# A change to a kernel

A Trainium2 kernel in Tile. Each change is traced through the code before it is run; then its result is given, and at the end why.

## The inputs

From the reference program:

~~~python
D_MODEL = 2048
BATCH = 1
SEQ = 256
DEPTH = 2
N_MIXERS = 2
N_S5_LAYERS = (DEPTH + N_MIXERS - 1) // N_MIXERS
N_ATTN_LAYERS = DEPTH // N_MIXERS
S5_GROUP = 16
S5_GROUPS = D_MODEL // S5_GROUP
S5_STATE = 64
S5_DIRS = 2
S5_DT_MIN = 1e-3
S5_DT_MAX = 1e-1
HEAD_DIM = 64
N_Q_HEADS = D_MODEL // HEAD_DIM
N_KV_HEADS = 4
GQA_GROUP = N_Q_HEADS // N_KV_HEADS
WINDOW = 128
BLOCK = 128
ROPE_THETA = 10000.0
D_FF = 4 * D_MODEL
NORM_EPS = 1e-6
NEG_INF = -1e30
kernel_name = "hybrid_s5_swa_sqrelu_encoder"
~~~

The reference program's inputs, by name, type and shape:

~~~text
x: float32 [1, 256, 2048]
positions: int32 [1, 256]
s5_norm: float32 [1, 2048]
s5_a_re: float32 [1, 2, 128, 64]
s5_a_im: float32 [1, 2, 128, 64]
s5_log_step: float32 [1, 2, 128]
s5_b_re: float32 [1, 2, 128, 64, 16]
s5_b_im: float32 [1, 2, 128, 64, 16]
s5_c_re: float32 [1, 2, 128, 16, 64]
s5_c_im: float32 [1, 2, 128, 16, 64]
s5_d: float32 [1, 2048]
s5_w_glu_a: float32 [1, 2048, 2048]
s5_w_glu_b: float32 [1, 2048, 2048]
attn_norm: float32 [1, 2048]
attn_w_qkv: float32 [1, 2048, 2560]
attn_q_gain: float32 [1, 64]
attn_k_gain: float32 [1, 64]
attn_sink: float32 [1, 32]
attn_w_o: float32 [1, 2048, 2048]
mlp_norm: float32 [2, 2048]
mlp_w_up: float32 [2, 2048, 8192]
mlp_w_down: float32 [2, 8192, 2048]
~~~

## The kernel

This version passes the check below. Parts that the changes do not touch are left out, as marked.

~~~python
import math
from contextlib import ExitStack
import numpy as np
import concourse.bass as bass
import concourse.tile as tile
from concourse import mybir
from concourse.masks import make_identity
F32 = mybir.dt.float32
F32R = mybir.dt.float32r
I32 = mybir.dt.int32
AF = mybir.ActivationFunctionType
ALU = mybir.AluOpType
AX = mybir.AxisListType
P = 128
D = 2048
L = 256
FF = 8192
G = 128
T = 4
NC = L // T
KT = D // P
EPS = 1e-6
KQ = ((1, 2, 3, 0), (0, 1, 2, 3))
NEG = -1e30
HS = ((0, 5, 6, 7, 12, 13, 14, 15, 16), (1, 9, 10, 11, 19, 20, 21, 22, 23))
class Arena:
    def __init__(self, pool, bounds):
        self.pool, self.live = pool, {}
        self.slots = [[lo, hi, None, None] for lo, hi in zip(bounds, bounds[1:])]
    def get(self, name, shape, dtype=F32, top=False, at=None, lo=0):
        size = -(-int(np.prod(shape)) // 32) * 32
        kind = F32R if dtype == F32R else F32
        fits = []
        for s in self.slots:
            regs = sorted(r for r in self.live.values() if s[0] <= r[0] < s[1])
            if regs and s[2] != kind:
                continue
            end = max(s[0], lo)
            for a, b in regs + [(s[1], s[1])]:
                if at is not None:
                    if end <= at and at + size <= a:
                        fits.append((s, at))
                elif a - end >= size:
                    fits.append((s, a - size if top else end))
                end = max(end, b)
        assert fits and name not in self.live, (name, size, at, self.live)
        s, at = fits[-1 if top else 0]
        if s[2] != kind:
            tag = "slot%d" % s[0]
            s[2], s[3] = kind, self.pool.tile([P, s[1] - s[0]], kind, name=tag, tag=tag)
        self.live[name] = (at, at + size)
        at -= s[0]
        v = s[3][:, at:at + int(np.prod(shape))]
        if dtype != kind:
            v = v.bitcast(dtype)
        if len(shape) > 1:
            ax = "abcdef"[:len(shape)]
            v = v.rearrange("p (%s) -> p %s" % (" ".join(ax), " ".join(ax)), **dict(zip(ax, shape)))
        return v
    def free(self, *names):
        for n in names:
            for k in [k for k in self.live if k == n or k.startswith(n + "#")]:
                del self.live[k]
    def ring(self, name, n, shape, dtype=F32, at=None, lo=0):
        size = -(-int(np.prod(shape)) // 32) * 32
        return Ring([self.get("%s#%d" % (name, i), shape, dtype, at=None if at is None else at + i * size, lo=lo)
                     for i in range(n)])
class Ring:
    def __init__(self, tiles):
        self.tiles, self.i = tiles, -1
    def next(self):
        self.i = (self.i + 1) % len(self.tiles)
        return self.tiles[self.i]
class Scope:
    def __init__(self, ar, name, bufs, lo=0):
        self.ar, self.name, self.bufs, self.rings, self.lo = ar, name, bufs, {}, lo
    def reserve(self, name, n, dtype=F32, bufs=None):
        if name not in self.rings:
            self.rings[name] = self.ar.ring(self.name + "." + name, bufs or self.bufs, [n],
                                            F32R if dtype == F32R else F32, lo=self.lo)
    def tile(self, shape, dtype, name, bufs=None):
        n = int(np.prod(shape[1:]))
        self.reserve(name, n, dtype, bufs)
        t = self.rings[name].next()[:, :n]
        if dtype not in (F32, F32R):
            t = t.bitcast(dtype)
        if len(shape) > 2:
            ax = "abcdef"[:len(shape) - 1]
            t = t.rearrange("p (%s) -> p %s" % (" ".join(ax), " ".join(ax)), **dict(zip(ax, shape[1:])))
        return t
    def close(self):
        for n in self.rings:
            self.ar.free(self.name + "." + n)
def interleave(main, *others):
    others = [[g, r, 0.0] for g, r in others]
    for _ in main:
        for o in list(others):
            o[2] += o[1]
            while o[2] >= 1:
                o[2] -= 1
                if next(o[0], o) is o:
                    others.remove(o)
                    break
    for o in others:
        for _ in o[0]:
            pass
def later(g, n):
    for _ in range(n):
        yield
    yield from g
def drain(g):
    for _ in g:
        pass
class Kernel:
    def __init__(self, ctx, tc, d):
        self.ctx, self.tc, self.nc, self.d = ctx, tc, tc.nc, d
        nc = tc.nc
        self.const = ctx.enter_context(tc.tile_pool(name="const", bufs=1))
        self.ps = ctx.enter_context(tc.tile_pool(name="ps", bufs=8, space=bass.MemoryType.PSUM))
        self.dram = ctx.enter_context(tc.tile_pool(name="dram", bufs=8, space=bass.MemoryType.DRAM))
        self.small = ctx.enter_context(tc.tile_pool(name="small", bufs=2))
        self.ident = self.const.tile([P, P], F32, name="ident")
        make_identity(nc, self.ident)
        self.ones = self.const.tile([P, P], F32, name="ones")
        nc.vector.memset(self.ones, 1.0)
        self.ar = Arena(self.const, [0, 7168, 13312, 15360, 19456, 23552, 31744, 39936, 44032, 48128, 49664, 52224])
    def bank(self):
        return self.ps.tile([P, 512], F32, name="bank")
    def rsqrt_steps(self, y, v, n):
        e = self.nc.vector
        hv = self.small.tile([P, n], F32, name="rs_h")
        t = self.small.tile([P, n], F32, name="rs_t")
        e.tensor_scalar(y.bitcast(I32), v.bitcast(I32), -0.5, 1597463007.0, op0=ALU.mult, op1=ALU.add)
        e.tensor_scalar_mul(hv, v, -0.5)
        for _ in range(3):
# ... lines 136 to 143 left out
    def rsqrt(self, y, v, n):
        drain(self.rsqrt_steps(y, v, n))
    def exp_steps(self, out, x, n, pool):
        v = self.nc.vector
        k = pool.tile([P, n], F32, name="ex_k")
        r = pool.tile([P, n], F32, name="ex_r")
        e = pool.tile([P, n], I32, name="ex_e")
        xc = pool.tile([P, n], F32, name="ex_x")
# ... lines 152 to 171 left out
    def sincos_steps(self, s, c, x, n, pool):
        nc, v = self.nc, self.nc.vector
        k = pool.tile([P, n], F32, name="sc_k")
        r = pool.tile([P, n], F32, name="sc_r")
        h = pool.tile([P, n], F32, name="sc_h")
# ... lines 177 to 198 left out
    def sincos(self, *a):
        drain(self.sincos_steps(*a))
    def cmul(self, e, o, a, b, t):
        e.tensor_mul(t[0], a[0], b[0])
        e.tensor_mul(t[1], a[1], b[1])
        e.tensor_sub(o[0], t[0], t[1])
        e.tensor_mul(t[0], a[0], b[1])
        e.tensor_mul(t[1], a[1], b[0])
        e.tensor_add(o[1], t[0], t[1])
    def s5_setup(self):
        nc, d, ar = self.nc, self.d, self.ar
# ... lines 210 to 219 left out
        self.msk = ar.get("msk", [16], at=48128)
        self.dcol = ar.get("dcol", [32], at=48160)
        nc.scalar.dma_start(self.msk, d["dmask"])
        nc.scalar.dma_start(self.dcol, d["dcol"])
        self.u = [ar.get("u%d" % h, [32, 2, NC], at=(39936, 19456)[h]) for h in range(2)]
        self.tab = ar.get("tab", [3, T, G], at=44032)
        self.ta = ar.get("ta", [2, G, 10], at=49664)
        self.lsc = ar.get("lsc", [3, G], at=48320)
        u2 = [ar.get("u2%d" % h, [32, 2, T * 16], at=(15360, 27648)[h]) for h in range(2)]
        sq = ar.get("sq", [64, 16], at=14336)
        tp = Scope(ar, "st", 1, 45952)
        tb = Scope(ar, "sb", 1, 23552)
        rstd = self.small.tile([P, T], F32, name="rstd")
        def norm():
            ss = tp.tile([P, 2, T], F32, name="ss")
            for h in range(2):
                for t in range(T):
                    a.activation(sq[:, :32], xc[:, h, :, t, :], AF.Square, accum_out=ss[:, h, t:t + 1])
                yield
            sps = self.bank()
            for h in range(2):
                pe.matmul(sps[:, :T], lhsT=dd, rhs=ss[:, h], start=(h == 0), stop=(h == 1))
            ms = tp.tile([P, T], F32, name="ms")
            v.tensor_scalar(ms, sps[:, :T], 1.0 / D, EPS, op0=ALU.mult, op1=ALU.add)
            for h in range(2):
                gb = gn[:, h].rearrange("p (g o c) -> p g o c", g=32, o=1).broadcast_to([P, 32, T, 16])
                g.tensor_mul(xc[:, h], xc[:, h], gb)
            self.ms = ms
        def scale(h):
            for t in range(T):
                xb = xc[:, h, :, t, :].rearrange("p g (o c) -> p g o c", o=1).broadcast_to([P, 32, 2, 16])
                o = u2[h].rearrange("p g x (t c) -> p g x t c", t=T)[:, :, :, t, :]
                a.mul(o, xb, rstd[:, t:t + 1])
                yield
        def utrans(h):
            for i in range(0, 32, 4):
                yield
                b = self.bank()
                for j in range(4):
                    pe.transpose(b[:, j * P:(j + 1) * P], u2[h][:, i + j].rearrange("p x c -> p (x c)"), self.ident)
                a.copy(self.u[h][:, i:i + 4].rearrange("p g r c -> p (g r c)"), b)
        def u_scale():
            with self.tc.issue_after(self.evac.ins):
                drain(scale(1))
            ar.free("xc")
        def u_trans(h):
            drain(utrans(h))
            ar.free("u2%d" % h)
        def tables():
            are, aim, lst = prm[:, 0], prm[:, 1], prm[:, 2]
            step, mag, xr, xi, sn, cs = (tp.tile([P, G], F32, name=n) for n in ("step", "mag", "xr", "xi", "sn", "cs"))
            lam = self.lam = tb.tile([P, 2, 5, G], F32, name="lam")
            t2 = self.t2 = tb.tile([P, 2, 5, G], F32, name="t2")
# ... lines 273 to 282 left out
        def powers():
            lam, t2 = self.lam, self.t2
            for o, x, n in ((2, 1, 1), (3, 1, 2)):
                ov, av = lam[:, :, o:o + n], lam[:, :, x:x + n]
                br, bi = (lam[:, i:i + 1, x + n - 1:x + n].broadcast_to([P, 2, n, G]) for i in range(2))
                tv = t2[:, :, 0:n]
                v.tensor_mul(ov, av, br)
                v.tensor_mul(tv, av, bi)
                v.tensor_sub(ov[:, 0], ov[:, 0], tv[:, 1])
                v.tensor_add(ov[:, 1], ov[:, 1], tv[:, 0])
            H = P // 2
            tab = self.tab
            for lo in (0, H):
                s = slice(lo, lo + H)
                lr = lam[s, 0, 0:T] if lo else lam[s, 0, 0:T][:, ::-1]
                li = lam[s, 1, 0:T] if lo else lam[s, 1, 0:T][:, ::-1]
                a.copy(tab[s, 1], lr)
                v.scalar_tensor_tensor(tab[s, 0], lr, -1.0, li, op0=ALU.mult, op1=ALU.subtract)
                v.tensor_sub(tab[s, 2], li, lr)
            a.copy(self.lsc[:, 0], lam[:, 0, 4])
            a.mul(self.lsc[:, 1], lam[:, 1, 4], -1.0)
            a.copy(self.lsc[:, 2], lam[:, 1, 4])
        interleave(tables(), (later(norm(), 12), 0.5))
        drain(self.rsqrt_steps(rstd, self.ms, T))
        drain(scale(0))
        with self.tc.issue_after(self.rs.ins):
            powers()
        ar.free("sq", "gn", "dd")
        def out_tables():
            H = P // 2
# ... lines 313 to 315 left out
            den, nr = (tp.tile([P, G], F32, name=n) for n in ("step", "mag"))
            f = tb.tile([P, 2, G], F32, name="f")
# ... lines 318 to 332 left out
            fl = tb.tile([P, 2, 5, G], F32, name="fl")
            fb = [f[:, i:i + 1].broadcast_to([P, 5, G]) for i in range(2)]
            self.cmul(g, (fl[:, 0], fl[:, 1]), (lam[:, 0], lam[:, 1]), fb, (t2[:, 0], t2[:, 1]))
            yield
            ta = self.ta
            for dr in range(2):
                s = slice(dr * H, (dr + 1) * H)
                fr, fi = (fl[s, i] if dr == 0 else fl[s, i, ::-1] for i in range(2))
                for k, x, src, sg in ((0, 0, fr, 1.0), (0, 1, fi, -1.0), (1, 0, fi, -1.0), (1, 1, fr, -1.0)):
                    o = ta[x * H:(x + 1) * H, k, :, dr * 5:dr * 5 + 5].rearrange("p g s -> p s g")
                    a.mul(o, src, sg)
                    yield
        self.u_trans = u_trans
        return out_tables, u_scale, (tp, tb)
    def s5_a(self, h):
        nc, d = self.nc, self.d
        v, g, a, pe = nc.vector, nc.gpsimd, nc.scalar, nc.tensor
        H = P // 2
        e = v if h == 0 else g
        u, tab = self.u[h], self.tab
        def statein(b, pin):
            for i in range(0, 8, 4):
                bk = self.bank()
                for j in range(4):
                    gl = b * 8 + i + j
                    for ri in range(2):
                        for dr in range(2):
                            uu = u[:, gl // 2, gl % 2, :] if dr == 0 else u[:, gl // 2, gl % 2, ::-1]
                            c = (4 * ri + j) * NC
                            pe.matmul(bk[dr * H:(dr + 1) * H, c:c + NC],
                                      lhsT=pin[:, i + j, ri, dr * H:(dr + 1) * H], rhs=uu, start=True, stop=True)
                o = self.st[h][:, :, :, b * 8 + i:b * 8 + i + 4].rearrange("p k r g -> p r g k")
                self.evac = a.copy(o, bk.rearrange("p (r g k) -> p r g k", r=2, g=4))
        prev = None
        for b in range(8):
            g0 = h * 64 + b * 8
            bc = self.r_bca.next()
            nc.sync.dma_start(bc, d["bca"][h * 8 + b])
            bs = self.r_bs.next()
            e.tensor_add(bs, bc[:, 0], bc[:, 1])
            q = self.r_q.next()
            for k, src in ((0, bc[:, 1]), (1, bs), (2, bc[:, 0])):
                tb = tab[:, k, :, g0:g0 + 8].rearrange("p t (g o) -> p g t o", o=1).broadcast_to([P, 8, T, 16])
                sb = src.rearrange("p g (o c) -> p g o c", o=1).broadcast_to([P, 8, T, 16])
                e.tensor_mul(q[:, :, k], tb, sb)
                yield
            pin = self.r_pin.next()
            for i in range(0, 8, 2):
                bk = self.bank()
                for j in range(2):
                    qf = q[:, i + j].rearrange("p k t c -> p (k t c)")
                    for ri in range(2):
                        pe.transpose(bk[:, (2 * j + ri) * P:(2 * j + ri + 1) * P], qf[:, ri * H:ri * H + P], self.ident)
                po = pin[:, i:i + 2].rearrange("p g r c -> p (g r c)")
                if h == 0 and i == 6:
                    v.tensor_copy(po, bk)
                else:
                    self.evac = a.copy(po, bk)
                yield
            if prev is not None:
                if b == 1:
                    self.u_trans(h)
                    self.st.append(self.ar.get("st%d" % h, [NC, 2, 64], at=(31744, 23552)[h]))
                statein(*prev)
                yield
            prev = (b, pin)
        statein(*prev)
        yield
    def s5_lambda(self):
        self.lb = self.bank()[:, :384].rearrange("p (k g) -> p k g", k=3)
        self.nc.scalar.copy(self.lb, self.lsc)
    def s5_scan(self, h, after=None):
        v = self.nc.vector
        st, y = self.st[h], self.y[h]
        lb = self.lb[:, :, h * 64:(h + 1) * 64]
        lr, li = lb[:, 0:1].broadcast_to([P, 2, 64]), lb[:, 1:3]
        x = self.bank()[:, :128].rearrange("p (r g) -> p r g", r=2)
        for k in range(1, NC):
            with self.tc.issue_after(after.ins) if after and k == 1 else ExitStack():
                v.tensor_mul(x, lr, st[:, k - 1])
                v.tensor_mul(y, li, st[:, k - 1, ::-1])
            v.tensor_add(x, x, st[:, k])
            self.scanned = v.tensor_add(st[:, k], x, y)
            yield
    def s5_expand_steps(self, e, h, b, at):
        nc, d = self.nc, self.d
        g0 = h * 64 + b * 8
        bc = (self.r_bcv if e is nc.vector else self.r_bc).next()
        nc.sync.dma_start(bc, d["cp"][h * 8 + b])
        E = self.ex[h, b] = self.ar.get("E%d%d" % (h, b), [8, 10, 16], at=at)
        w = self.wt[e is nc.gpsimd]
        for dr in range(2):
            o = E[:, :, 5 * dr:5 * dr + 5, :]
            yield
            for k, dst in ((0, o), (1, w)):
                tb = self.ta[:, k, g0:g0 + 8, dr * 5:dr * 5 + 5].rearrange("p g (s o) -> p g s o", o=1).broadcast_to([P, 8, 5, 16])
                cb = bc[:, k, :, dr, :].rearrange("p g (o c) -> p g o c", o=1).broadcast_to([P, 8, 5, 16])
                e.tensor_mul(dst, tb, cb)
            e.tensor_add(o, o, w)
    def s5_expand(self, *a):
        drain(self.s5_expand_steps(*a))
    def s5_kern(self, h, b):
        nc, d = self.nc, self.d
        g = nc.gpsimd
        u = h * 8 + b
        bp = self.r_bp.next()
        nc.sync.dma_start(bp, d["bp"][u])
        E = self.ex[h, b]
        bk = self.bank()
        for j in range(8):
            q, c = j % 4, j // 4 * 160
            nc.tensor.matmul(bk[q * 32:(q + 1) * 32, c:c + 160], lhsT=bp[:, j],
                             rhs=E[:, j].rearrange("p s c -> p (s c)"), start=True, stop=True)
        md = self.r_md.next()
        mb = self.msk.rearrange("p (o c) -> p o c", o=1).broadcast_to([P, 2, 16])
        db = self.dcol[:, u * 2:u * 2 + 2].rearrange("p (g o) -> p g o", o=1).broadcast_to([P, 2, 16])
        g.tensor_mul(md, mb, db)
        kk = self.r_kk.next()
        nc.scalar.copy(kk[:, :, 48:208], bk[:, :320].rearrange("p (g c) -> p g c", g=2))
        if (h, b // 2) not in self.scr:
            self.scr[h, b // 2] = self.dram.tile([32, 4, 2, 512], F32, name="scr")
        scr = self.scr[h, b // 2]
        def finish():
            g.tensor_add(kk[:, :, 48:64], kk[:, :, 48:64], md)
            for q in range(4):
                nc.sync.dma_start(scr[:, q, b % 2], kk[q * 32:(q + 1) * 32].rearrange("p g c -> p (g c)"))
        return finish
    def s5_gather(self, h, m, at):
        tp = self.tp[h, m] = self.ar.get("tp%d%d" % (h, m), [16, 64], at=at)
        scr = self.scr[h, m].rearrange("p q x (s c) -> p (q x s) c", c=256)
        for dr in range(2):
            for s in range(T):
                w = (3 - s if dr == 0 else 12 - s) * 16
                self.nc.sync.dma_start(tp[dr * 64 + s * 16:dr * 64 + s * 16 + 16], scr[dr * 16:dr * 16 + 16, :, w:w + 64])
    def s5_kk(self, *ats):
        r = Ring([self.ar.get("kk#%d" % at, [2, 256], at=at) for at in ats])
        for kk in r.tiles:
            self.nc.gpsimd.memset(kk[:, :, 0:48], 0.0)
            self.nc.gpsimd.memset(kk[:, :, 208:256], 0.0)
        return r
    def s5_shift(self, h, b, eng):
        a = self.nc.scalar
        H = P // 2
        so = self.so[h, b] = self.r_so.next()
        sv = self.st[h][:, :, :, b * 8:(b + 1) * 8].rearrange("p k r g -> p g r k")
        for ri, cp in ((0, a.copy), (1, eng)):
            s = slice(ri * H, (ri + 1) * H)
            cp(so[s, :, 0, 1:NC], sv[0:H, :, ri, 0:NC - 1])
            cp(so[s, :, 1, 0:NC - 1], sv[H:P, :, ri, 0:NC - 1][:, :, ::-1])
    def s5_out(self, h, b):
        pe = self.nc.tensor
        H = P // 2
# ... lines 485 to 506 left out
    def s5_ztrans(self, h, kq):
        z = self.zt[h, kq]
        bk = self.bank()
        for t in range(T):
            self.nc.tensor.transpose(bk[:, t * P:(t + 1) * P], z[:, t], self.ident)
        bv = bk.rearrange("p (t r c) -> p r t c", t=T, r=2)
        o = [self.z[h][:, kq, :, i].rearrange("p r (t c) -> p r t c", t=T) for i in range(2)]
        self.nc.scalar.copy(o[0], bv)
        self.nc.vector.tensor_sub(o[1], bv, o[0].bitcast(F32))
    def wload(self):
        if self.wsrc:
            src = self.wsrc.pop(0)
            if src is None:
                self.wring(D)
                src = self.wsrc.pop(0)
            raw, hi, lo = (r.next() for r in self.wr)
            self.nc.sync.dma_start(raw, src)
            self.nc.scalar.copy(hi, raw)
            e = self.nc.gpsimd if len(self.wsrc) in self.wpool else self.nc.vector
            e.tensor_sub(lo, raw, hi.bitcast(F32))
            self.wq.append((hi, lo))
    def wring(self, n):
        ar = self.ar
        ar.free("wraw", "whi", "wlo")
        at = ((9216, 10240), (13312, 14336, 15360), (16384, 17408, 18432)) if n < D else \
            ((19456, 21504), (7168, 9216, 11264), (13312, 15360, 17408))
        self.wr = [Ring([ar.get("%s#%d" % (m, o), [n], dt, at=o) for o in a])
                   for m, dt, a in zip(("wraw", "whi", "wlo"), (F32, F32R, F32R), at)]
    def wnext(self, ahead=1):
        while len(self.wq) < 1 + ahead and self.wsrc and not (self.wq and self.wsrc[0] is None):
            self.wload()
        return self.wq.pop(0)
    def mm3(self, out, xh, xl, wh, wl, first, last):
        pe = self.nc.tensor
        pe.matmul(out, lhsT=xh, rhs=wh, start=first, stop=False)
        pe.matmul(out, lhsT=xl, rhs=wh, start=False, stop=False)
        pe.matmul(out, lhsT=xh, rhs=wl, start=False, stop=last)
    def norm_begin(self, n):
        self.gain_src = self.d["gains"][n]
        self.act = self.ar.get("act", [KT, 2, L], F32R, at=23552)
        self.ss = self.small.tile([P, 2, 4], F32, name="ss")
    def norm_gain(self, cb):
        gain = self.tmp.tile([P, 512], F32, name="gain")
        self.nc.sync.dma_start(gain, self.gain_src[:, cb * 512:(cb + 1) * 512])
        return gain
    def norm_pre(self, cb, tt, gain, hg):
        nc = self.nc
        r = self.resid[:, tt, cb * 512:(cb + 1) * 512]
        nc.gpsimd.tensor_mul(hg, r, gain)
        sq = self.tmp.tile([P, 512], F32, name="sq")
        nc.scalar.activation(sq, r, AF.Square, accum_out=self.ss[:, tt, cb:cb + 1])
    def norm_post(self, cb, tt, hg):
        nc = self.nc
        bk = self.bank()
        for j in range(4):
            nc.tensor.transpose(bk[:, j * P:(j + 1) * P], hg[:, j * P:(j + 1) * P], self.ident)
        o = self.act[:, cb * 4:(cb + 1) * 4, :, tt * P:(tt + 1) * P]
        bv = bk.rearrange("p (k c) -> p k c", k=4)
        nc.scalar.copy(o[:, :, 0], bv)
        nc.vector.tensor_sub(o[:, :, 1], bv, o[:, :, 0].bitcast(F32))
    def norm_end(self, tt):
        nc = self.nc
        if tt == 0:
            self.rstd = self.small.tile([P, 2], F32, name="rstd")
        ms = self.small.tile([P, 1], F32, name="ms")
        nc.vector.reduce_sum(ms, self.ss[:, tt, :], axis=AX.X)
        nc.vector.tensor_scalar(ms, ms, 1.0 / D, EPS, op0=ALU.mult, op1=ALU.add)
        self.rsqrt(self.rstd[:, tt:tt + 1], ms, 1)
    def rstd_row(self, rb):
        nc = self.nc
        bk = self.bank()
        for tt in range(2):
            dg = self.small.tile([P, P], F32, name="dg")
            nc.vector.tensor_scalar_mul(dg, self.ident, self.rstd[:, tt:tt + 1])
            nc.tensor.matmul(bk[:, tt * P:(tt + 1) * P], lhsT=self.ones, rhs=dg, start=True, stop=True)
        nc.vector.tensor_copy(rb, bk[:, :L])
    def zk(self, kt):
        return self.z[kt // 8][:, KQ[kt // 8][(kt % 8) // 2], kt % 2]
    def glu_mm(self, bk, kts):
        n = 1
        for i, kt in enumerate(kts):
            if i % n == 0:
                wh, wl = self.wnext()
                n = wh.shape[1] // 1024
                wh, wl = (w.rearrange("p (n x c) -> p n x c", n=n, x=2) for w in (wh, wl))
            for tt in range(2):
                xh, xl = (self.zk(kt)[:, j, tt * P:(tt + 1) * P] for j in range(2))
                for x in range(2):
                    self.mm3(bk[tt][x], xh, xl, wh[:, i % n, x], wl[:, i % n, x], kt == kts[0], kt == kts[-1])
            yield
    def glu_banks(self):
        return [[self.bank() for _ in range(2)] for _ in range(2)]
# ... lines 599 to 615 left out
    def glu_post(self, cb, bk):
# ... lines 617 to 620 left out
        for tt in range(2):
# ... lines 622 to 627 left out
            sg = self.tmp.tile([P, 512], F32, name="sq")
            nc.scalar.activation(sg, yb, AF.Sigmoid)
            y = self.tmp.tile([P, 512], F32, name="hg")
# ... lines 631 to 638 left out
    def glu_rest(self):
        post = None
        for cb in range(4):
            bk = self.glu_banks() if cb else self.bk0
            mm = self.glu_mm(bk, range(8, KT)) if cb else self.mm0
            if post is None:
                drain(mm)
            else:
                next(mm)
                interleave(mm, (post, 0.7))
            post = self.glu_post(cb, bk)
        return post
    def mlp(self, nxt, fin):
        nc, ar = self.nc, self.ar
# ... lines 653 to 655 left out
        rb = pool.tile([P, L], F32, name="rb", bufs=1)
        hTs = [ar.get("hT#%d" % i, [n, L], at=o) for i, (n, o) in enumerate(((32, 31744), (16, 39936), (16, 44032)))]
        def hT(kt):
            return hTs[0][:, kt] if kt < 32 else hTs[kt // 16 - 1][:, kt % 16]
        act = self.act
        def up_mm(bk, wh, wl, kts):
            for kt in kts:
                pe.matmul(bk, lhsT=wh[:, kt], rhs=act[:, kt].rearrange("p x c -> p (x c)"), start=(kt == 0), stop=False)
                pe.matmul(bk[:, :L], lhsT=wl[:, kt], rhs=act[:, kt, 0], start=False, stop=(kt == KT - 1))
        def up_post(fb, bk):
            t = pool.tile([P, L], F32, name="up_t")
            nc.scalar.copy(t, bk[:, L:])
            s = pool.tile([P, L], F32, name="up_s")
            nc.vector.tensor_add(s, bk[:, :L], t)
            nc.vector.scalar_tensor_tensor(s, s, 0.0, rb, op0=ALU.max, op1=ALU.mult)
            nc.scalar.activation(hT(fb), s, AF.Square)
        def wup():
            return (w.rearrange("p (k c) -> p k c", k=KT) for w in self.wnext())
# ... lines 674 to 698 left out
        NK = FF // P
        def split(kt):
            hh = pool.tile([P, L], F32R, name="hh", bufs=3)
            hl = pool.tile([P, L], F32R, name="hl", bufs=3)
            nc.scalar.copy(hh, hT(kt))
            nc.vector.tensor_sub(hl, hT(kt), hh.bitcast(F32))
            return hh, hl
        def down(kt, tt, hh, hl, wh, wl):
            ts = slice(tt * P, (tt + 1) * P)
            for x, w in ((hh, wh), (hl, wh), (hh, wl)):
                for cb in range(4):
                    pe.matmul(bks[tt][cb], lhsT=x[:, ts], rhs=w[:, cb * 512:(cb + 1) * 512],
                              start=(kt == 0 and w is wh and x is hh), stop=(kt == NK - 1 and w is wl))
# ... lines 712 to 715 left out
        bks = [[self.bank() for _ in range(4)] for _ in range(2)]
# ... lines 717 to 731 left out
        def end(tt):
            for cb in range(4):
                cs = slice(cb * 512, (cb + 1) * 512)
                gain = None if last else self.norm_gain(cb)
                nc.vector.tensor_add(self.resid[:, tt, cs], self.resid[:, tt, cs], bks[tt][cb])
                if last:
                    nc.sync.dma_start(self.d["out"][:, tt, cs], self.resid[:, tt, cs])
                else:
                    self.norm_pre(cb, tt, gain, hx[:, tt, cb])
            if not last:
                self.norm_end(tt)
        def post(tt):
            for cb in range(4):
                self.norm_post(cb, tt, hx[:, tt, cb])
                yield
# ... lines 747 to 756 left out
    def attn(self, fin):
        pool = Scope(self.ar, "at", 2, 39936)
        fin = self.attn_(pool, fin)
        pool.close()
        self.ar.free("aT")
        return fin
    def attn_setup(self, pool):
        nc, d, v = self.nc, self.d, self.nc.vector
        pos = pool.tile([P, 2], I32, name="pos", bufs=1)
        fr = pool.tile([P, 32], F32, name="fr", bufs=1)
        gq = pool.tile([P, 2, 64], F32, name="gq", bufs=1)
        self.bias = pool.tile([P, 2, L], F32, name="bias", bufs=1)
        self.sink = pool.tile([P, 32], F32, name="sink", bufs=1)
        for t, n in ((pos, "pos"), (fr, "freq"), (gq, "qkg"), (self.bias, "band"), (self.sink, "sink")):
            nc.gpsimd.dma_start(t, d[n])
        pf = pool.tile([P, 2], F32, name="pf", bufs=1)
        v.tensor_copy(pf, pos)
        self.ropeA = pool.tile([P, 2, 2, 64], F32, name="ropeA", bufs=1)
        self.ropeB = pool.tile([P, 2, 2, 64], F32, name="ropeB", bufs=1)
        ang = pool.tile([P, 2, 32], F32, name="ang", bufs=1)
        sn = pool.tile([P, 64], F32, name="sn", bufs=1)
        cs = pool.tile([P, 64], F32, name="cs", bufs=1)
# ... lines 779 to 788 left out
    def rope(self, pool, src, n, x, tt):
        v = self.nc.vector
        t1 = pool.tile([P, n, 2, 32], F32, name="rp_a") if n == 8 else self.tmp.tile([P, n, 2, 32], F32, name="gain")
        t2 = pool.tile([P, n, 2, 32], F32, name="rp_b", bufs=1) if n == 8 else self.tmp.tile([P, n, 2, 32], F32, name="sq")
        sv = src.rearrange("p (n s c) -> p n s c", n=n, s=2)
        A = self.ropeA[:, x, tt].rearrange("p (o s c) -> p o s c", o=1, s=2).broadcast_to([P, n, 2, 32])
        B = self.ropeB[:, x, tt].rearrange("p (o s c) -> p o s c", o=1, s=2).broadcast_to([P, n, 2, 32])
        v.tensor_mul(t1, sv, A)
        v.tensor_mul(t2, sv[:, :, ::-1], B)
        self.nc.gpsimd.tensor_add(t1, t1, t2)
        return t1.rearrange("p n s c -> p (n s c)")
    def head_r(self, pool, src, n, tt, scale, name):
        nc, v = self.nc, self.nc.vector
        sq = self.tmp.tile([P, 512], F32, name="sq")
        nc.scalar.activation(sq[:, :n * 64], src, AF.Square, scale=self.rstd[:, tt:tt + 1])
        ms = self.small.tile([P, n], F32, name="hms")
        v.reduce_sum(ms, sq[:, :n * 64].rearrange("p (n c) -> p n c", n=n), axis=AX.X)
        v.tensor_scalar(ms, ms, 1.0 / 64, EPS, op0=ALU.mult, op1=ALU.add)
        r = pool.tile([P, n], F32, name=name)
        self.rsqrt(r, ms, n)
        v.tensor_scalar(r, r, self.rstd[:, tt:tt + 1], scale, op0=ALU.mult, op1=ALU.mult)
        return r
    def attn_head(self, pool, g, banks):
        nc, v, a, pe = self.nc, self.nc.vector, self.nc.scalar, self.nc.tensor
        kT, vt = self.kT, self.vt
        def stages(tt):
            s = {}
            def rot():
                s["r"] = self.head_r(pool, banks[tt], 8, tt, 0.125, "r8")
                s["q"] = self.rope(pool, banks[tt], 8, 0, tt)
            def turn():
                bk = self.bank()
                for j in range(4):
                    pe.transpose(bk[:, j * P:(j + 1) * P], s["q"][:, j * P:(j + 1) * P], self.ident)
                s["qT"] = pool.tile([P, 4, P], F32, name="qT")
                a.copy(s["qT"].rearrange("p h c -> p (h c)"), bk)
                s["sm"] = pool.tile([P, 8, L], F32, name="sm")
                s["mx"] = self.small.tile([P, 8], F32, name="mx")
            def scores(hq):
                bks = [self.bank() for _ in range(2)]
                for i in range(2):
                    for j in range(2):
                        c = slice(j * 64, (j + 1) * 64)
                        pe.matmul(bks[j][:, i * L:(i + 1) * L], lhsT=s["qT"][c, 2 * hq + i], rhs=kT[c, g], start=True, stop=True)
                for i in range(2):
                    for j in range(2):
                        h = 2 * (2 * hq + i) + j
                        v.tensor_tensor_reduce(out=s["sm"][:, h], in0=bks[j][:, i * L:(i + 1) * L], in1=self.bias[:, tt],
                                               scale=1.0, scalar=-3.0e38, op0=ALU.add, op1=ALU.max, accum_out=s["mx"][:, h:h + 1])
            def soft():
                mx, sm = s["mx"], s["sm"]
                snk = self.sink[:, g * 8:(g + 1) * 8]
                nm = self.small.tile([P, 8], F32, name="nm")
                es = self.small.tile([P, 8], F32, name="es")
                den = self.small.tile([P, 8], F32, name="den")
# ... lines 844 to 854 left out
            def flip(hp):
                bk = self.bank()
                for j in range(2):
                    for kt in range(2):
                        pe.transpose(bk[:, (2 * j + kt) * P:(2 * j + kt + 1) * P], s["sm"][:, 2 * hp + j, kt * P:(kt + 1) * P], self.ident)
                pT = s["pT", hp] = pool.tile([P, 2, 2, P], F32, name="pT")
                a.copy(pT.rearrange("p a b c -> p (a b c)"), bk)
            def mix(hp):
                if hp == 0:
                    s["ob"] = self.bank()
                for j in range(2):
                    for kt in range(2):
                        pe.matmul(s["ob"][j * 64:(j + 1) * 64, hp * P:(hp + 1) * P], lhsT=vt[:, kt, g * 64:(g + 1) * 64],
                                  rhs=s["pT", hp][:, j, kt], start=(kt == 0), stop=(kt == 1))
                if hp == 3:
                    o = self.aT[:, g * 4:(g + 1) * 4, :, tt * P:(tt + 1) * P]
                    ov = s["ob"].rearrange("p (h c) -> p h c", h=4)
                    a.copy(o[:, :, 0], ov)
                    v.tensor_sub(o[:, :, 1], ov, o[:, :, 0].bitcast(F32))
# ... lines 874 to 876 left out
    def proj(self, x, bk, kts, k0, kn):
        for kg in kts:
            wh, wl = (w.rearrange("p (k c) -> p k c", k=4) for w in self.wnext())
            for k in range(4):
                self.proj_tile(x, bk, kg, wh, wl, (0, 1), k0, kn, (k,))
                yield
    def proj_tile(self, x, bk, kg, wh, wl, tts, k0, kn, ks=range(4)):
        for k in ks:
            kt = kg * 4 + k
            for tt in tts:
                xh, xl = (x[:, kt, i, tt * P:(tt + 1) * P] for i in range(2))
                self.mm3(bk[tt], xh, xl, wh[:, k], wl[:, k], kt == k0, kt == kn)
    def attn_(self, pool, fin):
# ... lines 890 to 892 left out
        self.kT = pool.tile([P, 4, L], F32, name="kT", bufs=1)
        self.vt = pool.tile([P, 2, L], F32, name="vt", bufs=1)
        bk = [self.bank() for _ in range(2)]
# ... lines 896 to 912 left out
        for tt in range(2):
            kb = bk[tt][:, :L]
            r = self.head_r(pool, kb, 4, tt, 1.0, "rk")
            kn = self.tmp.tile([P, 4, 64], F32, name="hg")
            v.tensor_mul(kn, kb.rearrange("p (n c) -> p n c", n=4), r.rearrange("p (n o) -> p n o", o=1).broadcast_to([P, 4, 64]))
            a.mul(self.vt[:, tt], bk[tt][:, L:], self.rstd[:, tt:tt + 1])
            k4 = self.rope(pool, kn.rearrange("p n c -> p (n c)"), 4, 1, tt)
            kd = pool.tile([P, 4, 2, 64], F32, name="pT")
# ... lines 921 to 923 left out
        def keys(tt):
            b = self.bank()
            for j in range(4):
                pe.transpose(b[:, j * P:(j + 1) * P], kr[tt][:, j].rearrange("p a c -> p (a c)"), self.ident)
            a.copy(self.kT[:, :, tt * P:(tt + 1) * P], b.rearrange("p (g c) -> p g c", g=4))
        ob = {}
        def mains():
            for g in range(4):
                bk = [self.bank() for _ in range(2)]
                yield from self.proj(self.act, bk, range(4), 0, KT - 1)
                st[g] = self.attn_head(pool, g, bk)
            for cb in range(2):
                ob[cb] = [self.bank() for _ in range(2)]
            for cb in range(2):
                yield from self.proj(self.aT, ob[cb], range(3), 0, KT - 1)
        st = {}
        for i, _ in enumerate(mains()):
            if i in (1, 2):
                keys(i - 1)
            for tt in range(2):
                for k, at in enumerate(HS[tt]):
                    g, r = divmod(i - 16 - at, 16)
                    if r == 0 and 0 <= g < 4:
                        st[g][tt][k]()
        self.ar.free("act")
        self.norm_begin(2)
        def fin(cb):
            gain = self.norm_gain(cb)
            hg = []
            for tt in range(2):
                cs = slice(cb * 512, (cb + 1) * 512)
                v.tensor_add(self.resid[:, tt, cs], self.resid[:, tt, cs], ob[cb][tt])
                hg.append(self.tmp.tile([P, 512], F32, name="hg"))
                self.norm_pre(cb, tt, gain, hg[tt])
                yield
            for tt in range(2):
                self.norm_post(cb, tt, hg[tt])
                yield
        def fins(*cbs):
            for cb in cbs:
                yield from fin(cb)
        for cb in range(2):
            drain(self.proj(self.aT, ob[cb], (3,), 0, KT - 1))
        for cb in range(2, 4):
            ob[cb] = [self.bank() for _ in range(2)]
            interleave(self.proj(self.aT, ob[cb], range(4), 0, KT - 1), (fins(0, 1) if cb == 2 else fins(2), 0.15))
        return fins(3)
    def run(self):
        nc, d, ar = self.nc, self.d, self.ar
# ... lines 973 to 975 left out
                     + [d["wqkv"][c, k] for c in range(5) for k in range(4)]
                     + [d["wo"][c, k] for c in range(2) for k in range(3)] + [d["wo"][c, 3] for c in range(2)]
                     + [d["wo"][c, k] for c in range(2, 4) for k in range(4)]
                     + [d["wup"][1, b] for b in range(64)] + [d["wdn"][1, b] for b in range(64)])
        v, g = nc.vector, nc.gpsimd
        v, g = nc.vector, nc.gpsimd
        out_tables, u_scale, tmps = self.s5_setup()
        self.ex, self.tp, self.so, self.zt, self.scr = {}, {}, {}, {}, {}
        self.r_md = ar.ring("md", 2, [2, 16], at=48192)
        self.r_q = ar.ring("q", 2, [8, 3, T, 16], at=4096)
        self.r_pin = ar.ring("pin", 2, [8, 2, P], at=7168)
        self.r_bca = ar.ring("bca", 2, [2, 8, 16], at=11264)
        self.r_bs = ar.ring("bs", 2, [8, 16], at=11776)
        self.r_bc = ar.ring("bc", 1, [2, 8, 2, 16], at=12032)
        self.wt = [ar.get("wt#0", [8, 5, 16], at=12544), ar.get("wt#1", [8, 5, 16], at=48960)]
        self.st = []
        self.y = [ar.get("y#%d" % h, [2, 64], at=48704 + 128 * h) for h in range(2)]
        self.s5_lambda()
        interleave(self.s5_a(0), (out_tables(), 0.2))
        u_scale()
        for t in tmps:
            t.close()
        ar.free("prm")
        self.r_bcv = ar.ring("bcv", 1, [2, 8, 2, 16], at=45568)
        self.r_bp = Ring([ar.get("bp#%d" % at, [8, 32], at=at) for at in (15104, 47872)])
        self.r_kk = self.s5_kk(14592, 47360)
        self.s5_expand(g, 0, 1, 13312)
        def fills(*units):
            for b, at in units:
                yield from self.s5_expand_steps(v, 0, b, at)
        interleave(self.s5_scan(0), (fills((0, 17920), (6, 15360), (7, 16640), (5, 2560)), 0.3))
        last = self.scanned
        def pool():
            for b, at in ((2, 46080), (3, 0), (4, 1280)):
                yield from self.s5_expand_steps(g, 0, b, at)
        def kerns():
            for b in (0, 1, 6, 7, 2, 5, 3):
                finish = self.s5_kern(0, b)
                yield
                finish()
        interleave(self.s5_a(1), (pool(), 0.14), (later(kerns(), 2), 0.11))
        ar.free("bca", "bs", "q", "pin", "tab", "bcv", "wt#0")
        self.s5_kern(0, 4)()
        for m in (1, 2, 3, 0):
            self.s5_gather(0, m, 7168 + 1024 * m)
        ar.free("kk", "bp", "bc")
        self.r_bc = ar.ring("bc", 1, [2, 8, 2, 16], at=12544)
        self.r_bp = ar.ring("bp", 1, [8, 32], at=13056)
        self.r_kk = self.s5_kk(6656)
        self.s5_expand(g, 1, 7, 11264)
        self.s5_kern(1, 7)()
        scan = self.s5_scan(1, last)
        def sc(n):
            for _ in range(n):
                next(scan, None)
        self.r_so = ar.ring("so", 2, [8, 2, NC], at=4096)
        self.r_z = ar.ring("zt", 1, [T, P], at=6144)
        for so in self.r_so.tiles:
            g.memset(so[:, :, 0, 0:1], 0.0)
            g.memset(so[:, :, 1, NC - 1:NC], 0.0)
        prev = None
        for i, b in enumerate((2, 3, 4, 5, 6, 7, 0, 1)):
# ... lines 1038 to 1040 left out
            if i == 1:
                self.z = [ar.get("z0", [4, 2, 2, L], F32R, at=44032)]
                self.s5_expand(g, 1, 6, 0)
            elif i == 3:
# ... lines 1045 to 1050 left out
        self.s5_ztrans(0, prev)
        ar.free("st0", "u0")
        self.r_kk.tiles += self.s5_kk(39168).tiles
        for b, at in ((3, 37888), (0, 39936), (1, 41216), (2, 42496)):
# ... lines 1055 to 1057 left out
        def glu(n, m=2):
            for _ in range(n):
                next(ge, None)
                sc(m)
        def kern(b):
            finish = self.s5_kern(1, b)
            glu(1)
            finish()
# ... lines 1066 to 1078 left out
        for b in range(8):
# ... lines 1080 to 1084 left out
            if b == 2:
                self.z.append(ar.get("z1", [4, 2, 2, L], F32R, at=39936))
            if b % 2 == 0 and b:
                self.s5_ztrans(1, b // 2 - 1)
        self.s5_ztrans(1, 3)
        ar.free("st1", "u1", "bc", "bp", "wt", "so", "zt", "y", "ta", "lsc", "msk", "dcol", "md", "kk")
        drain(ge)
        self.resid = ar.get("resid", [2, D], at=0)
        nc.scalar.dma_start(self.resid, d["xt"])
        self.tmp = Scope(ar, "tm", 2, 4096)
# ... lines 1095 to 1101 left out
DD = np.ascontiguousarray(np.tile(np.eye(H2, dtype=np.float32), (2, 2)))
DMASK = np.tile(np.concatenate([np.eye(16, dtype=np.float32), np.zeros((16, 16), np.float32)]), (4, 1))
GPERM = (np.arange(2)[:, None, None] * 64 + np.arange(2)[None, None, :] * 32 + np.arange(32)[None, :, None]).reshape(-1)
def lay_s5(x, s5_norm, s5_a_re, s5_a_im, s5_log_step, s5_b_re, s5_b_im, s5_c_re, s5_c_im, s5_d, **_):
    c = np.ascontiguousarray
    def gp(t):
        return t[:, GPERM].transpose(0, 2, 1).reshape(P, G)
    lst = np.broadcast_to(s5_log_step[0][:, :, None], (2, G, H2))
    prm = np.stack([gp(s5_a_re[0]), gp(s5_a_im[0]), gp(lst)], axis=1)
    B = [t[0][:, GPERM] for t in (s5_b_re, s5_b_im)]
    C = [t[0][:, GPERM] for t in (s5_c_re, s5_c_im)]
    bca = np.stack([t.transpose(0, 2, 1, 3).reshape(P, 16, 8, 16).transpose(1, 0, 2, 3) for t in B], axis=2)
# ... lines 1114 to 1133 left out
    def blocks(w, k):
        w = w.reshape(KT // k, k, P, -1, 512).transpose(3, 0, 2, 1, 4)
        return w
# ... lines 1137 to 1147 left out
TOK = 4 * (np.arange(L) % NC) + np.arange(L) // NC
FREQ = (np.float32(10000.0) ** (-np.arange(32, dtype=np.float32) * np.float32(2.0) / np.float32(64))).astype(np.float32)
BAND = np.ascontiguousarray(
    np.where(np.abs(TOK[:, None] - TOK[None, :]) <= 128, 0.0, NEG).astype(np.float32).reshape(2, P, L).transpose(1, 0, 2))
def kernel(**inputs):
# ... lines 1153 to 1157 left out
    d = {k: nc.dram_tensor("in_" + k, t.shape, mybir.dt.from_np(t.dtype), kind="ExternalInput").ap()
         for k, t in arrays.items()}
    d["out"] = nc.dram_tensor("out", (P, 2, D), F32, kind="ExternalOutput").ap()
# ... lines 1161 to 1168 left out
~~~

## The check

Each version is built for the chip and then run in the instruction-level simulator with its race detector on. The run must end, and the outputs must be finite and agree with the reference within bounds. A version can fail by a data race, a semaphore race, a deadlock, NaN or inf, wrong values, a read of memory that it has not written, or a refusal by the build. The simulator fills memory that was never written with NaN and refuses most reads of bytes that still belong to an earlier tile. Tile gives a tile its slot at its first write; tiles of one tag take their slots in the order in which the code first writes them, while other ready work may be reordered; a deadlock over slots is found when the kernel is built. The race detector takes semaphore waits and drains, with what follows from them, as order. Queue order serves between TensorE's matmuls and transposes, except in the row-tile case below; on another engine it does not order a compute instruction's write after an earlier compute instruction's read, whatever the distance. It also counts as data races, when nothing orders them, two engines on one PSUM bank and 32-partition quadrant, reads included; two matmuls from different row tiles of one tiling mode into one bank and quadrant; and two Pool instructions in which different Q7 cores both read or both write the same 16 partitions, the cores being counted from each operand's start partition. A wait on an engine's compute instruction covers its earlier compute instructions. Most reads of SBUF or PSUM bytes last written under another tensor's name are refused, padding included.

## Change 1, to the kernel above

~~~diff
--- before.py
+++ after.py
@@ -23,6 +23,8 @@
 KQ = ((1, 2, 3, 0), (0, 1, 2, 3))
 NEG = -1e30
 HS = ((0, 5, 6, 7, 12, 13, 14, 15, 16), (1, 9, 10, 11, 19, 20, 21, 22, 23))
+FA0 = ()
+FA1 = ()
 class Arena:
     def __init__(self, pool, bounds):
         self.pool, self.live = pool, {}
@@ -296,9 +298,9 @@
                 s = slice(lo, lo + H)
                 lr = lam[s, 0, 0:T] if lo else lam[s, 0, 0:T][:, ::-1]
                 li = lam[s, 1, 0:T] if lo else lam[s, 1, 0:T][:, ::-1]
-                a.copy(tab[s, 1], lr)
-                v.scalar_tensor_tensor(tab[s, 0], lr, -1.0, li, op0=ALU.mult, op1=ALU.subtract)
-                v.tensor_sub(tab[s, 2], li, lr)
+                a.copy(tab[s, 0], lr)
+                v.tensor_copy(tab[s, 1], li)
+                a.mul(tab[s, 2], li, -1.0)
             a.copy(self.lsc[:, 0], lam[:, 0, 4])
             a.mul(self.lsc[:, 1], lam[:, 1, 4], -1.0)
             a.copy(self.lsc[:, 2], lam[:, 1, 4])
@@ -348,46 +350,48 @@
         nc, d = self.nc, self.d
         v, g, a, pe = nc.vector, nc.gpsimd, nc.scalar, nc.tensor
         H = P // 2
-        e = v if h == 0 else g
+        e, fold = (v, FA0) if h == 0 else (g, FA1)
         u, tab = self.u[h], self.tab
         def statein(b, pin):
-            for i in range(0, 8, 4):
-                bk = self.bank()
-                for j in range(4):
-                    gl = b * 8 + i + j
-                    for ri in range(2):
-                        for dr in range(2):
-                            uu = u[:, gl // 2, gl % 2, :] if dr == 0 else u[:, gl // 2, gl % 2, ::-1]
-                            c = (4 * ri + j) * NC
-                            pe.matmul(bk[dr * H:(dr + 1) * H, c:c + NC],
-                                      lhsT=pin[:, i + j, ri, dr * H:(dr + 1) * H], rhs=uu, start=True, stop=True)
-                o = self.st[h][:, :, :, b * 8 + i:b * 8 + i + 4].rearrange("p k r g -> p r g k")
-                self.evac = a.copy(o, bk.rearrange("p (r g k) -> p r g k", r=2, g=4))
+            bks = [self.bank() for _ in range(2)]
+            for i in range(8):
+                gl = b * 8 + i
+                for ri in range(2):
+                    s = slice(ri * H, (ri + 1) * H)
+                    for dr in range(2):
+                        uu = u[s, gl // 2, gl % 2, :] if dr == 0 else u[s, gl // 2, gl % 2, ::-1]
+                        pe.matmul(bks[ri][dr * H:(dr + 1) * H, i * NC:(i + 1) * NC],
+                                  lhsT=pin[s, i, dr * H:(dr + 1) * H], rhs=uu, start=True, stop=True)
+            for ri in range(2):
+                o = self.st[h][:, :, ri, b * 8:b * 8 + 8].rearrange("p k g -> p g k")
+                self.evac = a.copy(o, bks[ri].rearrange("p (g k) -> p g k", g=8))
         prev = None
         for b in range(8):
             g0 = h * 64 + b * 8
             bc = self.r_bca.next()
             nc.sync.dma_start(bc, d["bca"][h * 8 + b])
-            bs = self.r_bs.next()
-            e.tensor_add(bs, bc[:, 0], bc[:, 1])
-            q = self.r_q.next()
-            for k, src in ((0, bc[:, 1]), (1, bs), (2, bc[:, 0])):
-                tb = tab[:, k, :, g0:g0 + 8].rearrange("p t (g o) -> p g t o", o=1).broadcast_to([P, 8, T, 16])
-                sb = src.rearrange("p g (o c) -> p g o c", o=1).broadcast_to([P, 8, T, 16])
-                e.tensor_mul(q[:, :, k], tb, sb)
-                yield
+            q = [self.r_q.next() for _ in range(2)]
+            for x in range(2):
+                for ri in range(2):
+                    k = 0 if x == 0 else 2 - ri
+                    tb = tab[:, k, :, g0:g0 + 8].rearrange("p t (g o) -> p g t o", o=1).broadcast_to([P, 8, T, 16])
+                    sb = bc[:, ri ^ x].rearrange("p g (o c) -> p g o c", o=1).broadcast_to([P, 8, T, 16])
+                    e.tensor_mul(q[x][:, :, ri], tb, sb)
+                    yield
+            if b in fold:
+                e.tensor_add(q[0], q[0], q[1])
             pin = self.r_pin.next()
-            for i in range(0, 8, 2):
+            for i in range(0, 8, 4):
                 bk = self.bank()
-                for j in range(2):
-                    qf = q[:, i + j].rearrange("p k t c -> p (k t c)")
-                    for ri in range(2):
-                        pe.transpose(bk[:, (2 * j + ri) * P:(2 * j + ri + 1) * P], qf[:, ri * H:ri * H + P], self.ident)
-                po = pin[:, i:i + 2].rearrange("p g r c -> p (g r c)")
-                if h == 0 and i == 6:
-                    v.tensor_copy(po, bk)
-                else:
-                    self.evac = a.copy(po, bk)
+                for j in range(4):
+                    o = bk[:, j * P:(j + 1) * P]
+                    q0, q1 = (t[:, i + j].rearrange("p r t c -> p (r t c)") for t in q)
+                    if b in fold:
+                        pe.transpose(o, q0, self.ident)
+                    else:
+                        pe.matmul(o, lhsT=q0, rhs=self.ident, start=True, stop=False)
+                        pe.matmul(o, lhsT=q1, rhs=self.ident, start=False, stop=True)
+                self.evac = a.copy(pin[:, i:i + 4].rearrange("p g c -> p (g c)"), bk)
                 yield
             if prev is not None:
                 if b == 1:
@@ -982,10 +986,9 @@
         out_tables, u_scale, tmps = self.s5_setup()
         self.ex, self.tp, self.so, self.zt, self.scr = {}, {}, {}, {}, {}
         self.r_md = ar.ring("md", 2, [2, 16], at=48192)
-        self.r_q = ar.ring("q", 2, [8, 3, T, 16], at=4096)
-        self.r_pin = ar.ring("pin", 2, [8, 2, P], at=7168)
+        self.r_q = Ring([ar.get("q#%d" % at, [8, 2, T, 16], at=at) for at in (4096, 5120, 6144, 7168)])
+        self.r_pin = ar.ring("pin", 2, [8, P], at=8192)
         self.r_bca = ar.ring("bca", 2, [2, 8, 16], at=11264)
-        self.r_bs = ar.ring("bs", 2, [8, 16], at=11776)
         self.r_bc = ar.ring("bc", 1, [2, 8, 2, 16], at=12032)
         self.wt = [ar.get("wt#0", [8, 5, 16], at=12544), ar.get("wt#1", [8, 5, 16], at=48960)]
         self.st = []
@@ -1014,7 +1017,7 @@
                 yield
                 finish()
         interleave(self.s5_a(1), (pool(), 0.14), (later(kerns(), 2), 0.11))
-        ar.free("bca", "bs", "q", "pin", "tab", "bcv", "wt#0")
+        ar.free("bca", "q", "pin", "tab", "bcv", "wt#0")
         self.s5_kern(0, 4)()
         for m in (1, 2, 3, 0):
             self.s5_gather(0, m, 7168 + 1024 * m)
~~~

### Trace

1. Hunks in order.
- `FA0 = ()`, `FA1 = ()`: `b in fold` is always false, so the two-matmul branch always runs.
- `powers`: `tab` now holds (lr, li, -li); writers are ScalarE, VectorE, ScalarE.
- `statein`: two banks `bks[ri]`, matmuls with K=64 on partitions `s`, one evacuation per `ri`.
- Product loop: `bs` is removed; two `q` tiles [8,2,T,16] per trip, four `tensor_mul`.
- Turn loop: accumulating matmuls against `self.ident` replace the transposes; `pin` is [8,128]; every evacuation is on ScalarE.
- `run`: `r_q` has four tiles at 4096, 5120, 6144, 7168; `pin` sits at 8192; `bs` is dropped from the allocation and from `free`.

2. Old arithmetic, for reference. q0 = tab0·Bim = (-lr-li)·Bim, q1 = lr·(Bre+Bim), q2 = (li-lr)·Bre. For ri=0 the transposed window was `qf[:, 0:128]` = (q0,q1), and for ri=1 `qf[:, 64:192]` = (q1,q2). The contraction ran over all 128 partitions of `u`. Do both halves of `u` hold the same data? `scale` writes `u2` from `xb` broadcast to `[P, 32, 2, 16]`, and `utrans` transposes "p (x c)", so the partitions of `u` are (x, t, c) with x a duplicate. Sums: q0+q1 = lr·Bre - li·Bim (real part), q1+q2 = lr·Bim + li·Bre (imaginary part).

3. New arithmetic, with `k = 0 if x == 0 else 2 - ri` and source `bc[:, ri ^ x]`.
- x=0, ri=0: tab0·bc0 = lr·Bre.
- x=0, ri=1: tab0·bc1 = lr·Bim.
- x=1, ri=0: k=2, bc1: -li·Bim.
- x=1, ri=1: k=1, bc0: li·Bre.
So q[0]+q[1] at ri=0 is lr·Bre - li·Bim and at ri=1 is lr·Bim + li·Bre, matching step 2. The reversed order `[:, ::-1]` for `lo == 0` is kept on both `lr` and `li`.

4. Turn loop. `q0` is [128, (r t c)] = 2·4·16 = 128 columns. `matmul(o, lhsT=q0, rhs=ident)` gives q0ᵀ: partitions (r,t,c), columns the state partition (dr, n). All operands are F32 in SBUF, K=M=N=128, output 128 columns within one bank. Do the four groups in one bank disturb each other's written-bits? j=0: start=True clears the bank's bits and writes columns 0:128; the second matmul finds those bits set and adds. j=1: start=True clears the bits again, but group 0 is finished and only bits are cleared, as the Trainium skill, "PSUM — Partial Sum Buffer", states. j=3 writes 384:512 likewise. No two groups are open together, and matmuls complete in program order. `a.copy` reads all 512 columns, all written, into `pin[:, i:i+4]` (4·128 = 512). i=0 and i=4 fill all eight groups of `pin`.

5. `statein` values. `lhsT=pin[s, i, dr*H:(dr+1)*H]` is [64,64] starting at partition ri·64; `rhs=u[s, ...]` starts at the same partition and holds (t,c) by the duplication. The output is `bks[ri][dr*64:(dr+1)*64, i*64:(i+1)*64]`; i=7 reaches column 512. With b=7, i=7: gl=63, `u[:, 31, 1]`, inside [32,2,NC]. Every group is start=True, stop=True, so nothing accumulates. The evacuation writes `st[h][:, :, ri, b*8:b*8+8]` as "p g k", shape [128,8,64], equal to the bank viewed with g=8. Both `ri` and b=0..7 cover the whole of `st[h]`.

6. Row tiles and banks. The new matmuls alternate between row tile 0 (ri=0) and row tile 64 (ri=1) with only queue order between them. Do two row tiles write one bank? ri=0 writes only `bks[0]` and ri=1 only `bks[1]`; both are separate `bank` tiles, live together until the two copies at the end, so they are different banks. `dr` selects the column tile, and different column tiles may share a bank on disjoint partitions.
Across tiles: can a row-64 matmul of one call meet a row-0 matmul in a reused slot? A new tile gets the slot only after release of the old one, which depends on its ScalarE copy, which waited on the last matmul into that bank. The first write of the new tile waits on that release, so a semaphore chain orders them. Each bank is read by ScalarE alone; the removed `v.tensor_copy(po, bk)` takes away a VectorE reader and adds none.

7. PSUM slots, 8 in the pool. During `s5_a(0)`: `lb` is held throughout, one or two turn banks and two `statein` banks are in use, plus `utrans` banks at b=1; each is released by a copy that needs no further slot. Within `statein`, `bks[0]` is written first, then `bks[1]`; in code order both are in use before either is copied, so two free slots let the matmuls run as written. During `s5_a(1)`: `lb` and `x` of `s5_scan(0)` are long-lived, leaving six. `s5_kern` banks are freed by `nc.scalar.copy(kk…)`. First writes follow code order, so tiles earlier in the code drain without depending on later ones, and two of six become free. No cycle forms. The printed lines of `out_tables` take no bank; part of it is left out.

8. Arena. Each `q` is 8·2·4·16 = 1024 elements: 4096–5120, 5120–6144, 6144–7168 lie in slot [0,7168), and 7168–8192 in slot [7168,13312). `pin#0` is 8192–9216 and `pin#1` 9216–10240; `bca` begins at 11264. The old layout occupied 4096–7168 (`q`) and 7168–11264 (`pin`), so the new regions are a subset of space already free there, and the `fits` assert holds. All are F32 kind. `E05` at 2560 ends at 3840, below 4096. Names `q#4096` and so on match `startswith("q#")`, so `ar.free("q")` releases them before `s5_gather` takes 7168+1024·m and `so` takes 4096.

9. Rings. Trip b=0 uses q tiles 0,1; b=1 uses 2,3; b=2 returns to 0,1, after the b=0 matmuls that read them were traced, so Tile sees the write-after-read on the slot tile. `pin`: b=0 tile 0, b=1 tile 1, then `statein(0, tile 0)` is traced at the end of trip 1, before trip 2 overwrites tile 0. The last `statein(*prev)` reads b=7's tile 1. Every `q` byte is written (both `ri`) before it is read, under the slot tile's name.

10. Engines. For h=1 the four `g.tensor_mul` have all operands starting at partition 0, so each Q7 core stays on its own partitions, and no operand is in PSUM. `v.tensor_copy(tab[s, 1], li)` has one SBUF input, so the two-quadrant hang does not apply; input and output are different regions. `a.mul(..., -1.0)` takes an immediate. The removed `tensor_add` into `bs` carried the wait on the `bc` DMA; the multiplies read `bc` directly and get their own.

11. Trace order. Yields per trip change from 3+4+1 to 4+2+1: h's total is 6+7·7+1 = 56 instead of 64. `interleave` drains leftovers afterwards, so `out_tables`, `pool` and `kerns` still finish. Does `kerns` outrun `pool`? At rate 0.11 with two idle steps, kern b=2 is next call 7, not reached in 56·0.11 ≈ 6 calls. `pool` gets 7 calls and is drained first by list order, so `ex[0,2]` and `ex[0,3]` exist before use. `self.evac` still names a ScalarE copy for `u_scale`.

12. Weighing. The values match the old formulas, the accumulation groups do not overlap, and space and slots fit. The riskiest new access is the pair of K=64 matmuls from different row tiles, closed by `bks = [self.bank() for _ in range(2)]` with `bks[ri]` as the output. The residual risk lies in left-out allocations and builder checks on the offset-64 operands. The version is expected to pass.

Verdict before the run: it passes the check (chance of passing: 85 in 100).

### Result

The version passed the check.

## Why change 1 passed

A near version failed with a data race:

~~~text
PsumBankConflict: PSUM bank conflict (core 0): PE WRITE(bank_305) and the earlier PE WRITE(bank_305) both use PSUM bank 4, partitions 0-31, and nothing orders them: the earlier instruction is PE instruction #67 and engine PE is only synchronized with PE instructions through #42. PSUM collision: two Tensor Engine matmuls from different row tiles (stationary operands at SBUF partitions 0 and 64, tiling mode 64x64) write the same PSUM bank quadrant (partitions 0-63 and 0-63) without ordering. The PE array runs different row tiles of one tiling mode concurrently; on trn2 this is NRT error 1004 (PSUM_COLLISION) at 4 or more fp32 columns per matmul and silently wrong sums at 1-2 columns.
[cut]
~~~

From that version to this one:

~~~diff
--- before.py
+++ after.py
@@ -354,17 +354,16 @@
         u, tab = self.u[h], self.tab
         def statein(b, pin):
-            for i in range(0, 8, 4):
-                bk = self.bank()
-                for j in range(4):
-                    gl = b * 8 + i + j
-                    for ri in range(2):
-                        for dr in range(2):
-                            s = slice(ri * H, (ri + 1) * H)
-                            uu = u[s, gl // 2, gl % 2, :] if dr == 0 else u[s, gl // 2, gl % 2, ::-1]
-                            c = (4 * ri + j) * NC
-                            pe.matmul(bk[dr * H:(dr + 1) * H, c:c + NC],
-                                      lhsT=pin[s, i + j, dr * H:(dr + 1) * H], rhs=uu, start=True, stop=True)
-                o = self.st[h][:, :, :, b * 8 + i:b * 8 + i + 4].rearrange("p k r g -> p r g k")
-                self.evac = a.copy(o, bk.rearrange("p (r g k) -> p r g k", r=2, g=4))
+            bks = [self.bank() for _ in range(2)]
+            for i in range(8):
+                gl = b * 8 + i
+                for ri in range(2):
+                    s = slice(ri * H, (ri + 1) * H)
+                    for dr in range(2):
+                        uu = u[s, gl // 2, gl % 2, :] if dr == 0 else u[s, gl // 2, gl % 2, ::-1]
+                        pe.matmul(bks[ri][dr * H:(dr + 1) * H, i * NC:(i + 1) * NC],
+                                  lhsT=pin[s, i, dr * H:(dr + 1) * H], rhs=uu, start=True, stop=True)
+            for ri in range(2):
+                o = self.st[h][:, :, ri, b * 8:b * 8 + 8].rearrange("p k g -> p g k")
+                self.evac = a.copy(o, bks[ri].rearrange("p (g k) -> p g k", g=8))
         prev = None
         for b in range(8):
~~~

The weakest place is `statein`. The change cuts the contraction to 64 partitions (`s = slice(ri * H, (ri + 1) * H)`), so `ri` now selects the row tile, 0 or 64. The message states the deciding rule, and the Trainium skill, "PSUM — Partial Sum Buffer", agrees: matmuls from different row tiles of one tiling mode run concurrently and must not write one bank and quadrant unordered. Queue order does not order them.

The near version sent both `ri` into one `bk`, at columns `c = (4 * ri + j) * NC`. Disjoint columns do not help. The message names stationary operands at partitions 0 and 64, mode 64x64, and output partitions 0-63 twice. That is likely the `dr == 0` matmuls of `ri` 0 and 1. Each writes NC = 64 columns, in the range for which the message gives error 1004.

Here `bks = [self.bank() for _ in range(2)]` with output `bks[ri][...]` gives each row tile its own live tile, hence its own bank; 8 groups of 64 columns fill its 512. The kernel before the change also put both `ri` in one bank, but its `lhsT=pin[:, i + j, ri, ...]` spanned all 128 partitions, one row tile. A chip run: not run.

The trace in hindsight. The forecast was right. Step 6 decided it: it asked whether two row tiles write one bank and closed the question with `bks[ri]`, exactly the lines that differ in the near version. One clause of step 11 is false: `pool` is not drained by list order after the loop. It has six yields, so its seventh call ends it inside `interleave`. The conclusion holds, since `ex[0,2]` and `ex[0,3]` are then complete before `kerns` reaches them. Step 7 rested partly on the left-out lines of `out_tables`, and step 8 on the left-out allocations of `s5_setup`, which it bounded by showing 4096 to 10240 inside the old 4096 to 11264. The result settles both for the build and the simulator, along with step 12's doubt about operands that start at partition 64.

To carry over. When a change narrows matmul operands to a partition slice so that they start at different partitions (0 and 64 here) in one tiling mode, check that each start partition writes its own PSUM tile, or that a wait or an explicit drain orders them; unordered, different columns of one bank and quadrant still collide.
